# A change to a kernel

A Trainium2 kernel in Tile. Each change is traced through the code before it is run; then its result is given, and at the end why.

## The inputs

From the reference program:

~~~python
D_MODEL = 1024
BATCH = 1
SEQ = 256
DEPTH = 2
DEC_BATCH = 8
DEC_SEQ = 1
PAST_LEN = 1024
PAGE_SIZE = 128
N_EVEN = (DEPTH + 1) // 2
N_ODD = DEPTH // 2
S5_WIDTH = D_MODEL // 2
S5_GROUP = 16
S5_GROUPS = S5_WIDTH // S5_GROUP
S5_STATE = 64
SWA_HEADS = 8
SWA_KV_HEADS = 2
SWA_HEAD_DIM = 64
SWA_WIDTH = SWA_HEADS * SWA_HEAD_DIM
WINDOW = 128
SWA_BLOCK = WINDOW
D_IN_EVEN = S5_WIDTH + SWA_WIDTH + 2 * SWA_KV_HEADS * SWA_HEAD_DIM
D_MIX_EVEN = S5_WIDTH + SWA_WIDTH
SSD_INNER = 2 * D_MODEL
SSD_HEAD_DIM = 64
SSD_HEADS = SSD_INNER // SSD_HEAD_DIM
SSD_GROUPS = 4
SSD_STATE = 128
SSD_CONV = 4
SSD_CHUNK = 128
SSD_CONV_DIM = SSD_INNER + 2 * SSD_GROUPS * SSD_STATE
D_IN_ODD = SSD_INNER + SSD_CONV_DIM + SSD_HEADS
PEER_HEADS = 8
PEER_KEYS = 128
PEER_EXPERTS = PEER_KEYS * PEER_KEYS
PEER_DK = 256
PEER_TOPK = 16
PEER_BLOCK = 256
DN_ALPHA = (2 * DEPTH) ** 0.25
DN_BETA = (8 * DEPTH) ** -0.25
LN_EPS = 1e-5
RMS_EPS = 1e-5
NEG_INF = -1e30
~~~

The reference program's inputs, by name, type and shape:

~~~text
x_prompt: float32 [1, 256, 1024]
x_sample: float32 [8, 1, 1024]
state_s5_re: float32 [1, 8, 32, 64]
state_s5_im: float32 [1, 8, 32, 64]
cache_swa_k: float32 [1, 8, 128, 2, 64]
cache_swa_v: float32 [1, 8, 128, 2, 64]
state_ssd: float32 [1, 8, 32, 64, 128]
state_conv: float32 [1, 8, 3, 3072]
w_in_even: float32 [1, 1024, 1280]
s5_lambda_re: float32 [1, 32, 64]
s5_lambda_im: float32 [1, 32, 64]
s5_log_dt: float32 [1, 32]
s5_b_re: float32 [1, 32, 64, 16]
s5_b_im: float32 [1, 32, 64, 16]
s5_c_re: float32 [1, 32, 16, 64]
s5_c_im: float32 [1, 32, 16, 64]
s5_d: float32 [1, 512]
s5_w_glu: float32 [1, 512, 512]
swa_sinks: float32 [1, 8]
w_out_even: float32 [1, 1024, 1024]
w_in_odd: float32 [1, 1024, 5152]
ssd_conv_w: float32 [1, 4, 3072]
ssd_conv_b: float32 [1, 3072]
ssd_dt_bias: float32 [1, 32]
ssd_a_log: float32 [1, 32]
ssd_d: float32 [1, 32]
ssd_norm_w: float32 [1, 2048]
w_out_odd: float32 [1, 2048, 1024]
ln1_g: float32 [2, 1024]
ln1_b: float32 [2, 1024]
ln2_g: float32 [2, 1024]
ln2_b: float32 [2, 1024]
peer_w_q: float32 [2, 1024, 2048]
peer_k1: float32 [2, 8, 128, 128]
peer_k2: float32 [2, 8, 128, 128]
peer_u: float32 [2, 16384, 1024]
peer_v: float32 [2, 16384, 1024]
~~~

## The kernel

This version passes the check below. Parts that the changes do not touch are left out, as marked.

~~~python
from contextlib import ExitStack
import concourse.bass as bass
import concourse.tile as tile
from concourse import mybir
from concourse.bass import ts
F32 = mybir.dt.float32
F32R = mybir.dt.float32r
BF = mybir.dt.bfloat16
I32 = mybir.dt.int32
U32 = mybir.dt.uint32
AF = mybir.ActivationFunctionType
ALU = mybir.AluOpType
AX = mybir.AxisListType
PSUM = bass.MemoryType.PSUM
FP16 = mybir.dt.float16
T = 264
NP = 256
NS = 8
ALPHA = 2.0 ** 0.5
EPS = 1e-5
RU, RQ = 1.15, 1.0
SLICE = 32
WHOLE = -1
AHEAD = 2
class Stream:
    def __init__(self, k, pool):
        self.k, self.pool, self.todo, self.ready, self.n = k, pool, [], [], 0
    def add(self, blocks):
        self.todo += blocks
    def prep(self, ahead=AHEAD):
        while len(self.ready) <= ahead and self.todo:
            key, src, pool_share = self.todo.pop(0)
            k, p = self.k, self.pool
            if pool_share == WHOLE:
                w = p.tile([128, 1024], F32, name="wl", bufs=4)
# ... lines 36 to 38 left out
            w = p.tile([128, 1024], F32, name="wr", bufs=3)
            k.nc.sync.dma_start(w, src)
            hi = p.tile([128, 1024], F32R, name="wh", bufs=4)
            k.nc.scalar.activation(hi, w, AF.Copy)
            lo = p.tile([128, 1024], F32R, name="wl", bufs=4)
# ... lines 44 to 47 left out
    def take(self, key, prep=True):
        if prep:
            self.prep()
        got, hi, lo = self.ready.pop(0)
        assert got == key, (got, key)
        return hi, lo
class K:
    def __init__(self, tc, ins, outs, ctx):
        self.tc, self.nc, self.ins, self.outs, self.ctx = tc, tc.nc, ins, outs, ctx
        self.const = ctx.enter_context(tc.tile_pool(name="const", bufs=1))
        self.stream = Stream(self, ctx.enter_context(tc.tile_pool(name="wp", bufs=3)))
        self.act = ctx.enter_context(tc.tile_pool(name="actp", bufs=1))
        self.ps = ctx.enter_context(tc.tile_pool(name="ps", bufs=2, space=PSUM))
        nc = self.nc
        self.ident = self.const.tile([128, 128], F32, name="ident")
# ... lines 63 to 65 left out
        self.ones = self.const.tile([128, 128], F32, name="ones")
        nc.vector.memset(self.ones, 1.0)
        self.iota16 = self.const.tile([128, 16], FP16, name="iota16")
        nc.gpsimd.iota(self.iota16, pattern=[[1, 16]], base=0, channel_multiplier=0,
                       allow_small_or_imprecise_dtypes=True)
        self.rep = self.const.tile([128, NS], F32, name="rep")
        nc.vector.tensor_reduce(self.rep, self.ident.rearrange("p (q t) -> p t q", t=NS), axis=AX.X, op=ALU.add)
        two = self.const.tile([128, 2], F32, name="c15eps")
# ... lines 74 to 76 left out
        self.gb = self.const.tile([128, 4, 2, 8], F32, name="gb")
        self.junk = self.const.tile([128, 1], F32, name="junk")
    def split(self, x, pool, name):
        nc = self.nc
        hi = pool.tile(list(x.shape), F32R, name=name + "h")
        lo = pool.tile(list(x.shape), F32R, name=name + "l")
        nc.scalar.activation(hi, x, AF.Copy)
        nc.vector.tensor_sub(lo, x, hi)
        return hi, lo
    def warm(self, scratch, n):
        for _ in range(n):
            self.nc.tensor.matmul(scratch[:, 0:128], self.ones, self.ones, start=True, stop=True, skip_group_check=True)
    def mm3(self, out, wh, wl, xh, xl, first, last):
        mm = self.nc.tensor.matmul
        mm(out, wh, xh, start=first, stop=False, skip_group_check=True)
        mm(out, wh, xl, start=False, stop=False, skip_group_check=True)
        mm(out, wl, xh, start=False, stop=last, skip_group_check=True)
    def linear(self, nm, nk, name, xs, use, bg=None, m=0, ahead=1, x=None, pair=True):
        while m < nm:
            w = 2 if pair and m == 0 else 1
            ps = [self.ps.tile([128, 512], F32, name="pmm") for _ in range(w)]
# ... lines 98 to 115 left out
def topk_head(k, pool, x, v, iu):
    V = k.nc.vector
    P = x.shape[0]
    for s in range(2):
        tmp = pool.tile([128, 128], F32, name="tkt")
        V.max(v[:, s, 0:8], x[:, s])
        V.match_replace(tmp[:P], v[:, s, 0:8], x[:, s], -3e38)
        V.max_index(iu[:, s, 0:8], v[:, s, 0:8], x[:, s])
        V.max(v[:, s, 8:16], tmp[:P])
        V.max_index(iu[:, s, 8:16], v[:, s, 8:16], tmp[:P])
        yield 0.95
def topk_pairs(k, pool, v, iu, P, G):
    nc = k.nc
    blk = pool.tile([128, 4, 32 * G], F32, name="ohG" if G > 1 else "tk1", bufs=2 if G > 1 else 1)
# ... lines 130 to 133 left out
    cand = pool.tile([128, G, 65], F32, name="tkc")
# ... lines 135 to 146 left out
    for g in range(G):
        x = cand[:P, g, :]
        tmp = pool.tile([128, 128], F32, name="tkt")
# ... lines 150 to 155 left out
    z = pool.tile([128, G], F32, name="tkz")
# ... lines 157 to 163 left out
    sh, r, q, t = (pool.tile([128, n], I32, name="kk", bufs=4) for _ in range(4))
# ... lines 165 to 175 left out
    for s in range(2):
        oh = pool.tile([128, n, 16], FP16, name="ohB" if G > 1 else "tkt", bufs=2 if G > 1 else 1)
# ... lines 178 to 195 left out
    def __init__(self):
        self.q, self.credit, self.clock, self.events = [], 0.0, 0.0, []
    def add(self, gen):
        self.q.append(gen)
    def later(self, us, fn):
        self.events.append((self.clock + us, fn))
    def step(self):
        while self.events and self.events[0][0] <= self.clock:
            self.events.pop(0)[1]()
        c = next(self.q[0], None)
        if c is None:
            self.q.pop(0)
            return 0.0
        self.clock += c
        return c
    def spend(self, us):
        self.credit += us
        while self.q and self.credit > 0:
            self.credit -= self.step()
        if not self.q:
            self.credit = 0.0
            self.clock += us
            while self.events:
                self.events.pop(0)[1]()
    def finish(self, gen):
        while gen in self.q:
            self.step()
        self.credit = min(self.credit, 0.0)
def peer(k, layer, xh, xl, gb, out):
    tc, nc, ins = k.tc, k.nc, k.ins
    V = nc.vector
    bg, slow = Background(), Background()
    with ExitStack() as es:
        big = es.enter_context(tc.tile_pool(name=f"pbig{layer}", bufs=1))
        tk = es.enter_context(tc.tile_pool(name=f"ptk{layer}", bufs=1))
        yp = es.enter_context(tc.tile_pool(name=f"py{layer}", bufs=1, space=PSUM))
        pg = es.enter_context(tc.tile_pool(name=f"pg{layer}", bufs=2, space=PSUM))
        es.enter_context(tc.manual_schedule())
        Y = [yp.tile([128, 512], F32, name=f"Y{i}") for i in range(4)]
        sc = big.tile([128, 2, 8, 2, 128], F32, name="S", bufs=3)
        qC = tk.tile([128, 2, 2, 128], F32, name="ohG", bufs=2)
        nc.gpsimd.memset(qC, 0.0)
        pC = Y[0]
        best = tk.tile([128, 2, 512], F32, name="ohB", bufs=2)
        tv, ti = (v.rearrange("p (c h s r) -> p c h s r", c=2, h=8, s=2) for v in (best[:, 0], best[:, 1].bitcast(U32)))
        tvC = tk.tile([128, 1, 2, 16], F32, name="tvC")
        tiC = tk.tile([128, 1, 2, 16], U32, name="tiC")
        late = []
        kks, heads = [], [(h, s) for h in range(8) for s in range(2)]
        def fetch(queue):
            if heads:
                h, s = heads.pop(0)
                kks.append(tk.tile([128, 128], F32, name="kk", bufs=4))
                queue.dma_start(kks[-1], ins["k2" if s else "k1"][layer, :, h])
        for _ in range(2):
            fetch(nc.gpsimd)
        def q_use(m, p):
# ... lines 253 to 255 left out
            q = tk.tile([128, T], F32, name="ah" if s else "al", bufs=2)
# ... lines 257 to 265 left out
        def scores(h, s, kk, q):
            ps = pg.tile([128, 512], F32, name="pgen")
            for c in range(2):
                nc.tensor.matmul(ps[:, ts(c, 128)], q[:, ts(c, 128)], kk, start=True, stop=True,
                                 skip_group_check=True)
            nc.tensor.matmul(pC[:, ts(s, 128)], qC[:, s, h % 2], kk, start=h == 0 and s == 0, stop=h == 7,
                             skip_group_check=True)
            nc.scalar.activation(sc[:, :, h, s], ps[:, 0:256].rearrange("p (c k) -> p c k", c=2), AF.Copy)
            if s == 1:
                for c in range(2):
                    bg.add(topk_head(k, tk, sc[:, c, h], tv[:, c, h], ti[:, c, h]))
        iT = big.tile([128, 2, NP, 2], FP16, name="iT")
        gT = big.tile([128, 2, NP, 2], FP16, name="gT")
        def dense_routes():
            for c in range(2):
                yield from topk_pairs(k, tk, tv[:, c], ti[:, c], 128, 8)
                turn(c, *k.topk_out)
        def turn(c, res, gate):
            def transposes():
                p = pg.tile([128, 512], F32, name="pgen")
                for s in range(2):
                    nc.tensor.transpose(p[:, ts(s, 128)], res[:, s].rearrange("p g k -> p (g k)"), k.ident)
                nc.tensor.transpose(p[:, 256:384], gate.rearrange("p g k -> p (g k)"), k.ident)
                def copies():
                    V.tensor_copy(iT[:, :, ts(c, 128)], p[:, 0:256].rearrange("p (s t o) -> p s t o", s=2, o=1)
                                  .to_broadcast([128, 2, 128, 2]))
                    g = p[:, 256:384, None].to_broadcast([128, 128, 2])
                    V.tensor_copy(gT[:, 0, ts(c, 128)], g)
                    V.tensor_sub(gT[:, 1, ts(c, 128)], g, gT[:, 0, ts(c, 128)])
                bg.later(2.0, copies)
            bg.later(3.0, transposes)
        two = k.act.tile([128, 2112], F32, name="x")
# ... lines 298 to 300 left out
        def gathered():
# ... lines 302 to 304 left out
            idx = tk.tile([128, 8], I32, name="idx")
            gc = tk.tile([128, 8], F32, name="gc")
            for d in range(2):
                P, R = slice(64 * d, 64 * d + 64), slice(8 * d, 8 * d + 8)
                V.scalar_tensor_tensor(idx[P], res[P, 0, 0, R], 128.0, res[P, 1, 0, R], op0=ALU.mult, op1=ALU.add)
                V.tensor_copy(gc[P], gate[P, 0, R])
            xrep = tk.tile([128, 8, 16, NS], F32, name="grow", bufs=2)
            V.tensor_copy(xrep, xs[:, :, None].to_broadcast([128, 8, 16, NS]))
            yield 2.0
            for half in range(2):
                p = pg.tile([128, 512], F32, name="pgen")
# ... lines 316 to 320 left out
            h = tk.tile([128, 8], F32, name="hC")
            scr = tk.tile([128, 1024], BF, name="tkc")
            act = tk.tile([128, 8], F32, name="actC")
            def row(tab, c):
                u = tk.tile([128, 1024], F32, name="grow", bufs=2)
                nc.gpsimd.indirect_dma_start(out=u, out_offset=None, in_=ins[f"{tab}{layer}"],
                                             in_offset=bass.IndirectOffsetOnAxis(ap=idx[:, c:c + 1], axis=0))
                return u
# ... lines 329 to 344 left out
        S = {}
        def up(s, us, us2=0.0, then=None):
            S[s] = big.tile([128, SLICE, NP], F32, name="S", bufs=3)
            for e2 in range(0, SLICE, 2):
                p = k.ps.tile([128, 512], F32, name="pmm")
# ... lines 350 to 360 left out
        def weigh(pair):
# ... lines 362 to 365 left out
            def products():
                t0, B, AG, h = one.pop(0)
                p = pg.tile([128, 512], F32, name="pgen")
                for t in range(tb):
                    for g in range(2):
                        nc.tensor.matmul(p[:, t * n:(t + 1) * n], B[:, tb * h + t], AG[:, tb * h + t, g],
                                         start=g == 0 and t == 0, stop=g == 1 and t == tb - 1, skip_group_check=True)
                two.append((t0 + tb * h, p))
            def apply():
                t0, p = two.pop(0)
                v = p.rearrange("p (t i) -> p i t", t=tb)
                for i, s in enumerate(pair):
                    o = S[s][:, :, t0:t0 + tb]
                    V.tensor_tensor(o, o, v[:, i * SLICE:(i + 1) * SLICE], op=ALU.mult)
            def spread(v, n):
                return v.rearrange("p t (o b) -> p t o b", o=1).to_broadcast([128, nt, n // 2, 2])
            cols = lambda v: v.rearrange("p t (a b) -> p t a b", b=2)
            def onehot(out, s, i, n, tt):
                V.tensor_tensor(cols(out), iotah[:, i:i + n].rearrange("p (o a b) -> p o a b", o=1, b=2)
                                .to_broadcast([128, nt, n // 2, 2]), spread(iT[:, s, tt], n), op=ALU.is_equal)
            for t0 in range(0, NP, nt):
                tt = slice(t0, t0 + nt)
                B = tk.tile([128, nt, 128], FP16, name="ohB", bufs=2)
# ... lines 389 to 393 left out
                AG = tk.tile([128, nt, 2, n], FP16, name="ohG", bufs=2)
# ... lines 395 to 410 left out
        def part(s, e2):
            v = S[s][:, e2:e2 + 2]
            ah = tk.tile([128, 2, NP], F32R, name="ah", bufs=2)
            nc.scalar.activation(ah, v, AF.Copy)
            al = tk.tile([128, 2, NP], F32R, name="al", bufs=2)
            V.tensor_sub(al, v, ah)
            return ah, al
# ... lines 418 to 426 left out
                def row(d, i, wh, wl):
                    f, c = divmod(i, 2)
                    k.mm3(Y[i], ah[:, d, ts(c, 128)], al[:, d, ts(c, 128)], wh[:, ts(f, 512)], wl[:, ts(f, 512)],
                          e0 + d == 0, e0 + d == 127)
# ... lines 431 to 449 left out
        def residual():
            pc = pg.tile([128, 512], F32, name="pgen")
# ... lines 452 to 455 left out
            x = k.act.tile([128, 8, T], F32, name="x")
# ... lines 457 to 468 left out
        iotah = big.tile([128, 128], FP16, name="iotah")
# ... lines 470 to 479 left out
        def settle(g, s):
            def f():
                if g:
                    bg.finish(g)
                parts.append(part(s, 0))
            return f
# ... lines 486 to 498 left out
        def evacuate(i):
            flat[i] = tk.tile([128, 512], F32, name="ohB", bufs=2)
            nc.scalar.activation(flat[i], Y[i], AF.Copy)
        def upright(i):
            f, c = divmod(i, 2)
            p = k.ps.tile([128, 512], F32, name="pmm")
            for j in range(4):
                nc.tensor.transpose(p[:, ts(j, 128)], flat[i][:, ts(j, 128)], k.ident)
            o = box[0][:, 4 * f:4 * f + 4, ts(c, 128)]
            V.scalar_tensor_tensor(o, o, ALPHA, p.rearrange("p (j t) -> p j t", j=4), op0=ALU.mult, op1=ALU.add)
            if c:
                norms[0].wait += range(4 * f, 4 * f + 4)
        def total(i):
            evacuate(i)
            if i == 0:
                norms.append(Norm(k, box[0], gb, out))
                norms[0].start(pg.tile([128, 512], F32, name="pgen"))
            else:
                upright(i - 1)
            if i == 3:
                while norms[0].wait:
                    norms[0].feed()
                upright(3)
# ... lines 522 to 524 left out
        sq = big.tile([128, 9, T], F32, name="S", bufs=3)
        return (x, *norm.finish(pg.tile([128, 512], F32, name="pgen"), lambda j: sq[:, j]))
class Norm:
    def __init__(self, k, x, gb, out=None):
        self.k, self.x, self.gb, self.out, self.wait = k, x, gb, out, []
    def start(self, total):
        self.total = total[:, :T]
    def feed(self):
        j = self.wait.pop(0)
        self.k.nc.tensor.matmul(self.total, self.k.ones, self.x[:, j], start=j == 0, stop=j == 7, skip_group_check=True)
    def done(self, j):
        self.wait.append(j)
        if len(self.wait) > 2:
            self.feed()
    def finish(self, squares, tmp):
        k, x, gb = self.k, self.x, self.gb
        nc, V, Act = k.nc, k.nc.vector, k.nc.scalar.activation
# ... lines 542 to 544 left out
        for j in range(8):
            V.scalar_tensor_tensor(x[:, j], self.total, -1.0 / 1024, x[:, j], op0=ALU.mult, op1=ALU.add)
            sq = tmp(j)
            Act(sq, x[:, j], AF.Square)
            nc.tensor.matmul(squares[:, :T], k.ones, sq, start=j == 0, stop=j == 7, skip_group_check=True)
        if self.out is None:
            k.warm(self.total, 16)
        rstd = tmp(8)
        Act(rstd, squares[:, :T], AF.Sqrt, bias=k.eps, scale=1.0 / 1024)
        V.reciprocal(rstd, rstd)
        if self.out is None:
            xh = k.act.tile([128, 8, T], F32R, name="xh")
            xl = k.act.tile([128, 8, T], F32R, name="xl")
        scale = lambda j: V.scalar_tensor_tensor(x[:, j], x[:, j], gb[:, 0, j:j + 1], rstd, op0=ALU.mult, op1=ALU.mult)
        scale(0)
        for j in range(8):
            if self.out is None:
# ... lines 562 to 566 left out
            if j < 7:
                scale(j + 1)
            if self.out is None:
                V.scalar_tensor_tensor(xl[:, j], x[:, j], gb[:, 1, j:j + 1], xh[:, j], op0=ALU.add, op1=ALU.subtract)
        return (xh, xl) if self.out is None else (None, None)
TWO_PI = (6.28125, 1.9340515136718750e-03, 1.2556659145e-06)
MAGIC = 12582912.0
PI_IN = 3.1415925
SB = 128
TAB_AT = (0, 2, 2, 5, 4, 2, 3, 2, 2, 2)
STEPS = 0
TURN = 2
TAB0 = 4
FL = {5: 2, 6: 2, 7: 2, 8: 0, 3: 1}
SEQ = "FBFFFAAFSBFFFBBFFAFBAFSSBSABFBSFAFBSBFFFBFFAFFBPBASASFFHGF"
LEVELS = 8
class S5:
    def __init__(self, k, pool, pb, pg, proj):
        self.k, self.pool, self.pb, self.pg, self.proj = k, pool, pb, pg, proj
        nc, ins = k.nc, k.ins
        self.par = pool.tile([128, 3, 16], F32, name="s5par")
        nc.scalar.dma_start(self.par, ins["s5par"])
        big = pool.tile([128, 1796], F32, name="s5in")
# ... lines 590 to 594 left out
        self.lev = pool.tile([128, LEVELS], F32, name="s5lev")
# ... lines 596 to 598 left out
        self.hs = pool.tile([128, 2, 16, NS], F32, name="hs")
        self.hp = pool.tile([128, 2, 16], F32, name="hp")
        self.y = pool.tile([128, 4, T], F32, name="gel")
        self.tab = pool.tile([128, 2, 16, SB], F32, name="s5tab")
        nc.gpsimd.memset(self.tab[:, 0, :, 0:1], 1.0)
        nc.gpsimd.memset(self.tab[:, 1, :, 0:1], 0.0)
        self.z = pool.tile([128, 2, 16, 32], F32, name="sc0")
        nc.gpsimd.memset(self.z, 0.0)
    def angles(self):
        k, pool = self.k, self.pool
        nc, V, Act = k.nc, k.nc.vector, k.nc.scalar.activation
        lr, li, dt = self.par[:, 0], self.par[:, 1], self.par[:, 2]
        w = self.w = pool.tile([128, 7, 16], F32, name="s5w")
# ... lines 612 to 617 left out
        ang = pool.tile([128, 2, LEVELS, 16], F32, name="s5ang")
        u = pool.tile([128, LEVELS, 16], F32, name="s5u")
# ... lines 620 to 622 left out
        V.tensor_scalar(u, th, 0.15915494309189535, MAGIC, op0=ALU.mult, op1=ALU.add)
# ... lines 624 to 626 left out
        V.tensor_scalar(u, th, 1.5707964, None, op0=ALU.is_gt)
        V.tensor_scalar(co, th, 1.5707963267948966, None, op0=ALU.add)
# ... lines 629 to 633 left out
    def inputs(self):
        k, pool, w = self.k, self.pool, self.w
        nc, V, G, Act = k.nc, k.nc.vector, k.nc.gpsimd, k.nc.scalar.activation
# ... lines 637 to 644 left out
        ab = self.ab = pool.tile([128, 2, 16], F32, name="s5ab")
        both = lambda l: (self.rad[:, None].to_broadcast([128, 2, 16]), self.cs[:, :, l])
        V.tensor_tensor(ab, *both(0), op=ALU.mult)
        nr = pool.tile([128, 16], F32, name="s5nr")
# ... lines 649 to 657 left out
        cy = self.cy = pool.tile([128, 3, 16], F32, name="s5cy")
# ... lines 659 to 661 left out
        bt = pool.tile([128, 4, 2, T], F32, name="pl", bufs=2)
# ... lines 663 to 665 left out
        for s in range(2):
            for g in range(2):
                P = slice(64 * g, 64 * g + 64)
                G.tensor_tensor(z[P, s, :, 16 * g:16 * g + 16], bt[2 * s][P], bt[2 * s + 1][P],
                                op=ALU.add if s else ALU.subtract)
    def turn(self):
        k = self.k
        self.bbT = self.pool.tile([128, 2, 4, 128], F32, name="s5bbT")
        for s in range(2):
            p = self.pg.tile([128, 512], F32, name="pgen")
            for jj in range(4):
                k.nc.tensor.transpose(p[:, ts(jj, 128)], self.z[:, s, 4 * jj:4 * jj + 4].rearrange("p j c -> p (j c)"),
                                      k.ident)
            k.nc.scalar.activation(self.bbT[:, s], p.rearrange("p (j c) -> p j c", j=4), AF.Copy)
    def steps(self):
        k, pool = self.k, self.pool
        G, Act = k.nc.gpsimd, k.nc.scalar.activation
        dec = self.dec = pool.tile([128, 16, SB], F32, name="s5dec")
        Act(dec, self.rad[:, :, None].to_broadcast([128, 16, SB]), AF.Copy)
        G.memset(dec[:, :, 0:1], 0.0)
        ah = self.ah = pool.tile([128, 2, 16, NS], F32, name="s5ah")
        t = pool.tile([128, 2, 16, NS], F32, name="s5aht")
        A = [self.ab[:, s, :, None].to_broadcast([128, 16, NS]) for s in range(2)]
# ... lines 689 to 694 left out
        self.cn = pool.tile([128, 2, 16, 32], F32, name="s5cn")
        Act(self.cn, self.c, AF.Copy, scale=-1.0)
        dD = self.dD = pool.tile([128, 4, 128], F32, name="s5dD")
        G.tensor_tensor(dD, k.ident[:, None].to_broadcast([128, 4, 128]), self.dsk[:, :, None].to_broadcast([128, 4, 128]),
                        op=ALU.mult)
    def table(self):
        k, pool = self.k, self.pool
        V = k.nc.vector
        tab = self.tab
        V.tensor_copy(tab[:, :, :, 1], self.cs[:, :, 0])
        t = pool.tile([128, 4, 2, T], F32, name="pl", bufs=2).rearrange("p a b t -> p (a b t)")[:, 0:2048]
# ... lines 706 to 720 left out
    def drive(self, u):
        mm = self.k.nc.tensor.matmul
        jj, h = divmod(u, 2)
        self.bu = [self.pb.tile([128, 2, 512], F32, name=f"pbu{s}") for s in range(2)]
        for s in range(2):
            for i in range(2):
                R = slice(32 * (2 * h + i), 32 * (2 * h + i) + 32)
                mm(self.bu[s][:, i, 0:T], self.bbT[R, s, jj], self.proj[R, jj], start=True, stop=True,
                   skip_group_check=True)
    def tabs(self, u, w):
        return self.tab[:, w, 2 * u:2 * u + 2, None].to_broadcast([128, 2, 2, SB])
    def turned(self, u):
        k, pool = self.k, self.pool
        V, G = k.nc.vector, k.nc.gpsimd
        rot = pool.tile([128, 2, 2, 2, SB], F32, name="rot", bufs=2)
        mul = pool.tile([128, 2, 2, 2, SB], F32, name="mul", bufs=2)
# ... lines 737 to 739 left out
        V.tensor_tensor(r[0], b[0], cos, op=ALU.mult)
# ... lines 741 to 743 left out
        V.tensor_tensor(r[1], b[1], cos, op=ALU.mult)
# ... lines 745 to 749 left out
    def scan(self, u, h):
        rot, r = self.rot[u]
        V, G = self.k.nc.vector, self.k.nc.gpsimd
# ... lines 753 to 757 left out
        if h == 0:
            g, o = rot[:, 0, :, :, SB - 1], rot[:, 1, :, :, 0]
            t = self.pool.tile([128, 2, 2, 2], F32, name="s5t", bufs=2)
# ... lines 761 to 765 left out
    def states(self, u):
        k, pool = self.k, self.pool
        V, G, Act = k.nc.vector, k.nc.gpsimd, k.nc.scalar.activation
        rot, r = self.rot.pop(u)
        j = slice(2 * u, 2 * u + 2)
        pl = pool.tile([128, 4, 2, T], F32, name="pl", bufs=2)
# ... lines 772 to 778 left out
    def read(self, u):
# ... lines 780 to 782 left out
        if h == 0:
            self.out = self.pg.tile([128, 512], F32, name="pgen")
            mm(self.out[:, 0:T], self.dD[:, jj], self.proj[:, jj], start=True, stop=False, skip_group_check=True)
        for v, (c, n) in enumerate(((self.c[:, 0], T), (self.cn[:, 0], NP), (self.cn[:, 1], T), (self.cn[:, 1], NP))):
            for i in range(2):
                R = slice(32 * (2 * h + i), 32 * (2 * h + i) + 32)
                mm(self.out[R, 0:n], c[:, 2 * u + i], pl[:, v, i, 0:n], start=False, stop=v == 3 and h == 1,
                   skip_group_check=True)
        return self.out if h else None
def even_mixer(k, x, norm, mixed):
    tc, nc, ins, outs = k.tc, k.nc, k.ins, k.outs
    V, G, Act = nc.vector, nc.gpsimd, nc.scalar.activation
    U, KK, VV, Q = 0, 4, 5, 6
    with ExitStack() as es:
        pool = es.enter_context(tc.tile_pool(name="ev", bufs=1))
        pb = es.enter_context(tc.tile_pool(name="evpb", bufs=1, space=PSUM))
        pg = es.enter_context(tc.tile_pool(name="evpg", bufs=2, space=PSUM))
        es.enter_context(tc.manual_schedule())
        gen = lambda: pg.tile([128, 512], F32, name="pgen")
        proj = pool.tile([128, 10, T], F32, name="proj")
        s5 = S5(k, pool, pb, pg, proj)
        kT, vT = proj[:, KK], proj[:, VV]
        att = pool.tile([128, 394], F32, name="att")
        dist, sinks, sdist, ssink = att[:, 0:256], att[:, 256:264], att[0:64, 264:392], att[0:64, 392:393]
        KT = pool.tile([128, NS, 128], F32, name="KT")
        VS = pool.tile([128, NS, 128], F32, name="VS")
        qb = pool.tile([128, NS * 64], F32, name="qb")
        vn = pool.tile([128, 2, 128], F32, name="vn")
        G.memset(qb, 0.0)
        def load_x(i):
            j = slice(4 * i, 4 * i + 4)
            nc.sync.dma_start(x[:, j], ins["x"][:, j])
        def values():
            p = gen()
            for c in range(2):
                nc.tensor.transpose(p[:, ts(c, 128)], vT[:, ts(c, 128)], k.ident)
            nc.tensor.transpose(p[:NS, 256:384], vT[:, NP:T], k.ident)
            Act(vn, p[:, 0:256].rearrange("p (c d) -> p c d", c=2), AF.Copy)
            vs = pool.tile([NS, 128], F32, name="vs")
            Act(vs, p[:NS, 256:384], AF.Copy)
            nc.scalar.dma_start(VS[127:128], vs)
            G.tensor_copy(KT[:, :, 127:128], kT[:, NP:T, None])
        def soft(sc, P, H, sk):
            m = pool.tile([128, 4, 8], F32, name="swm", bufs=3)
            mx, den, es_, _ = (m[:P, i, :H] for i in range(4))
            V.tensor_reduce(mx, sc, axis=AX.X, op=ALU.max)
            V.tensor_tensor(mx, mx, sk, op=ALU.max)
            V.tensor_sub(es_, sk, mx)
            V.tensor_scalar(mx, mx, -1.0, None, op0=ALU.mult)
            yield
            Act(es_, es_, AF.Exp)
            for h in range(H):
                Act(sc[:, h], sc[:, h], AF.Exp, bias=mx[:, h:h + 1], accum_out=den[:, h:h + 1])
            yield
            V.tensor_add(den, den, es_)
            V.reciprocal(den, den)
            yield
            for h in range(H):
                Act(sc[:, h], sc[:, h], AF.Copy, scale=den[:, h:h + 1])
            yield
        def window(blk):
            nk = 1 + blk
            n = 128 * nk
            sc = pool.tile([128, 8, n], F32, name=f"sc{blk}")
            hb = 4 // nk
            for g in range(2):
                for r0 in range(0, 4, hb):
                    p = k.ps.tile([128, 512], F32, name="pmm")
                    R = slice(64 * g, 64 * g + 64)
                    for i in range(hb):
                        nc.tensor.matmul(p[:, i * n:(i + 1) * n], proj[R, Q + r0 + i, ts(blk, 128)], kT[R, 0:n],
                                         start=True, stop=True, skip_group_check=True)
                    for i in range(hb):
                        h = 4 * g + r0 + i
                        V.scalar_tensor_tensor(sc[:, h], dist[:, 256 - n:], -(2.0 ** -(h + 1)), p[:, i * n:(i + 1) * n],
                                               op0=ALU.mult, op1=ALU.add)
                    yield
            yield from soft(sc, 128, 8, sinks)
            PT = pool.tile([128, 2, nk, 4, 128], F32, name=f"PT{blk}")
            for g in range(2):
                for c in range(nk):
                    p = k.ps.tile([128, 512], F32, name="pmm")
                    for r in range(4):
                        nc.tensor.transpose(p[:, ts(r, 128)], sc[:, 4 * g + r, ts(c, 128)], k.ident)
                    Act(PT[:, g, c], p.rearrange("p (r q) -> p r q", r=4), AF.Copy)
                    yield
            p = k.ps.tile([128, 512], F32, name="pmm")
            for g in range(2):
                for c in range(nk):
                    nc.tensor.matmul(p[64 * g:64 * g + 64], vn[:, c, 64 * g:64 * g + 64],
                                     PT[:, g, c].rearrange("p r q -> p (r q)"), start=c == 0, stop=c == nk - 1,
                                     skip_group_check=True)
            Act(mix[:, 0:4, ts(blk, 128)], p.rearrange("p (r q) -> p r q", r=4), AF.Copy)
            yield
        def single():
            for h in range(8):
                r, g = divmod(h, 2)
                R = slice(64 * g, 64 * g + 64)
                G.tensor_copy(qb[R, h:h + 72 * 7 + 1:72], proj[R, Q + r, NP:T])
            yield
            p = k.ps.tile([128, 512], F32, name="pmm")
            for b in range(NS):
                nc.tensor.matmul(p[:64, 0:128], qb[:, ts(b, 64)], KT[:, b], start=b == 0, stop=b == NS - 1)
            ss = pool.tile([64, 1, 128], F32, name="ss")
# ... lines 887 to 889 left out
            p = k.ps.tile([128, 512], F32, name="pmm")
            nc.tensor.transpose(p[:, 0:64], ss[:, 0], k.ident[:64, :64])
            sT = pool.tile([128, 64], F32, name="sT")
            Act(sT, p[:, 0:64], AF.Copy)
            yield
            p = k.ps.tile([128, 512], F32, name="pmm")
            for b in range(NS):
                for g in range(2):
                    nc.tensor.matmul(p[64 * g:64 * g + 64, b * 4:b * 4 + 4], VS[:, b, 64 * g:64 * g + 64],
                                     sT[:, b * 8 + g:b * 8 + 8:2], start=True, stop=True, skip_group_check=True)
            Act(mix[:, 0:4, NP:T], p[:, 0:32].rearrange("p (b r) -> p r b", b=NS), AF.Copy)
            yield
# ... lines 902 to 916 left out
        def use(m, p):
            Act(proj[:, m], p[:, :T], AF.Copy, scale=0.125 if m >= Q else 1.0)
            if m == STEPS:
                s5.steps()
# ... lines 921 to 924 left out
            for _ in range(TAB_AT[m]):
# ... lines 926 to 951 left out
        g = s5.y
        k.linear(10, 8, "wie", None, use, x=x, pair=False)
        for _ in tab:
            pass
        mix = k.act.tile([128, 8, T], F32, name="xh")
        nc.sync.dma_start(outs["p_k"], kT[:, 128:256])
        nc.sync.dma_start(outs["p_v"], vT[:, 128:256])
        nc.sync.dma_start(outs["s_k"], KT)
        nc.sync.dma_start(outs["s_v"], VS)
        def gelu(j):
            Act(g[:, j], g[:, j], AF.Gelu_apprx_tanh)
        def half(a):
            for j in range(4 * a, 4 * a + 4):
                for p, (_, w) in zip(po, wo):
                    nc.tensor.matmul(p[:, :T], w[:, ts(j, 128)], mix[:, j], start=j == 0, stop=j == 7,
                                     skip_group_check=True)
        gens = {"F": flow, "A": window(0), "B": window(1), "S": single()}
        for c in SEQ:
            if c == "P":
                k.stream.prep(3)
            elif c == "H":
                wg, wo = ([k.stream.take((nm, i), False) for i in range(2)] for nm in ("wglu", "woe"))
                po = [k.ps.tile([128, 512], F32, name="pmm") for _ in range(2)]
                half(0)
# ... lines 976 to 982 left out
        pgl = [pb.tile([128, 2, 512], F32, name=f"pbu{s}") for s in range(2)]
        for j in range(4):
            for m in range(4):
                nc.tensor.matmul(pgl[m // 2][:, m % 2, 0:T], wg[m // 2][1][:, ts(m % 2 * 4 + j, 128)], g[:, j],
                                 start=j == 0, stop=j == 3, skip_group_check=True)
        for m in range(4):
            w = pool.tile([128, 2, T], F32, name="hh", bufs=2)[:, 0]
            Act(w, pgl[m // 2][:, m % 2, 0:T], AF.Tanh, scale=0.5)
            V.scalar_tensor_tensor(w, w, 1.0, g[:, m], op0=ALU.add, op1=ALU.mult)
            Act(mix[:, 4 + m], w, AF.Copy, scale=0.5)
        nc.sync.dma_start(outs["p_s5"], s5.hp)
        nc.sync.dma_start(outs["s_s5"], s5.hs)
        norm.start(gen())
        def woe_use(m, p):
            mixed(m, p)
            norm.done(m)
# ... lines 999 to 1004 left out
        def tmp(j):
            if j == 8:
                return pool.tile([128, T], F32, name="std")
            if j % 2 == 0:
                pairs.append(pool.tile([128, 2, T], F32, name="hh", bufs=2))
            return pairs[-1][:, j % 2]
        return norm.finish(gen(), tmp)
START = (2, 4, 6, 7, 8, 10, 12, 13, 15, 17, 18, 20, 21, 24, 25, 26)
SAMPLES = (0, 0, 1, 3, 3, 3, 4, 6, 9, 10, 12, 14, 16, 19, 21, 23, 25, 28, 30, 31, 31)
LAST = 29
ORDER = "STUWRK"
ST_ACT = (5, 7, 10, 12)
SEG_ACT = (0, 1, 2, 3, 4, 6, 9, 12, 13, 14)
WIO_POOL = "01011122022202020222020002220222020202022"
WOO_POOL = "0010010010000110"
def odd_mixer(k, xh, xl, norm, mixed):
    tc, nc, ins, outs = k.tc, k.nc, k.ins, k.outs
    V = nc.vector
    Act = nc.scalar.activation
    with ExitStack() as es:
        pool = es.enter_context(tc.tile_pool(name="od", bufs=1))
        pg = es.enter_context(tc.tile_pool(name="odpg", bufs=5, space=PSUM))
        p1 = es.enter_context(tc.tile_pool(name="odp1", bufs=1, space=PSUM))
        es.enter_context(tc.manual_schedule())
        gen = lambda: pg.tile([128, 512], F32, name="pgen")
        odd = pool.tile([128, 154], F32, name="oddpar")
# ... lines 1031 to 1034 left out
        hist = pool.tile([128, 4, 24, NS], F32, name="hist")
        nc.gpsimd.dma_start(hist[:, 0:3], ins["conv0"])
        identr = pool.tile([64, 32], F32R, name="identr")
        for i in (0, 32):
            V.tensor_copy(identr[i:i + 32], k.ident[i:i + 32, i:i + 32])
        sel = lambda n, r: identr[:32 + n, r:r + 1].to_broadcast([32 + n, 128])
        sdr = pool.tile([32 + NS, 2, 512], F32R, name="sdr")
        past = pool.tile([128, 128], F32, name="past")
        nc.gpsimd.affine_select(out=past, in_=k.ones, pattern=[[1, 128]], compare_op=ALU.is_ge, fill=0.0, base=0,
                                channel_multiplier=-1)
        xbc = pool.tile([128, 24, T], F32, name="xbc")
        szs = pool.tile([128, 16, NS], F32, name="szs")
        pc = pool.tile([128, 24, 3], F32, name="pc")
        dt = pool.tile([32, T], F32, name="dt")
        acs = pool.tile([32, 2, T], F32, name="acs")
        acr = pool.tile([64, NP], F32R, name="acr")
        dec8 = pool.tile([32, 8], F32, name="dec8")
        nat = pool.tile([128, 3, 2, 32], F32, name="nat")
        snat = pool.tile([NS, 32], F32, name="snat")
        bc = pool.tile([128, 10, 32], F32, name="bc")
        Bn = pool.tile([128, 2, 4, 128], F32, name="Bn")
        cb = pool.tile([128, 2, 4, 128], F32, name="cb")
        sqa = pool.tile([128, T], F32, name="sqa")
        Cd = pool.tile([128, 4, NS * NS], F32, name="Cd")
        ys = pool.tile([128, 16, NS], F32, name="ys")
        sqs = pool.tile([128, 16, NS], F32, name="sqs")
        ysw = pool.tile([128, 16, NS], F32, name="ysw")
        acs_v = acs[:, 0]
        def softplus(p):
            w = pool.tile([32, 5, T], F32, name="yl")
            x, e, z, z2, o = (w[:, i] for i in range(5))
            V.tensor_scalar(x, p[:32, :T], hp[:, 0:1], None, op0=ALU.add)
            Act(e, x, AF.Abs)
            Act(e, e, AF.Exp, scale=-1.0)
            Act(hp[:, 1:2], hp[:, 1:2], AF.Exp)
            yield
# ... lines 1071 to 1091 left out
            dg = pool.tile([32, 10, 32], F32, name="yh")
            for c in range(2):
                nc.gpsimd.tensor_tensor(dg[:, c], acs_v[:, 128 * c + 127:128 * c + 128].to_broadcast([32, 32]),
                                        k.ident[:32, 0:32], op=ALU.mult)
            nc.gpsimd.tensor_tensor(dg[:, 2:10], dec8[:, :, None].to_broadcast([32, 8, 32]),
                                    k.ident[:32, None, 0:32].to_broadcast([32, 8, 32]), op=ALU.mult)
            yield
            V.tensor_sub(acr[32:64], acs_v[:, 0:NP], acr[0:32])
            yield
            p = gen()
            for c in range(2):
                nc.tensor.transpose(p[:, c * 32:c * 32 + 32], acs_v[:, ts(c, 128)], k.ident[:32, :32])
                nc.tensor.transpose(p[:, 64 + c * 32:96 + c * 32], dt[:, ts(c, 128)], k.ident[:32, :32])
            nc.tensor.transpose(p[:NS, 128:160], dt[:, NP:T], k.ident[:32, :32])
            q = gen()
            nc.tensor.matmul(q[:, 0:320], k.ones[:32, :], dg.rearrange("p a b -> p (a b)"), start=True, stop=True)
# ... lines 1108 to 1117 left out
        for j in range(0, 8, 2):
            nc.gpsimd.tensor_tensor(norm.x[:, j:j + 2], xh[:, j:j + 2], xl[:, j:j + 2], op=ALU.add)
        raws = [pool.tile([128, 3 + NP], F32, name=f"raw{i}") for i in range(2)]
        for raw in raws:
            nc.gpsimd.memset(raw[:, 0:3], 0.0)
        def conv(i, p):
            raw = raws[i % 2]
            y = pool.tile([128, T], F32, name="cy", bufs=3)[:, 0:NP]
            Act(raw[:, 3:], p[:, 0:NP], AF.Copy)
            Act(hist[:, 3, i], p[:, NP:T], AF.Copy)
            Act(y, raw[:, 0:NP], AF.Identity, scale=cw[:, i, 0:1], bias=cw[:, i, 4:5])
            nc.gpsimd.tensor_copy(pc[:, i], raw[:, NP:NP + 3])
            act_queue()
# ... lines 1131 to 1135 left out
            if i % 4 == 3:
                j = slice(i - 3, i + 1)
                sy = pool.tile([128, 2, 4, NS], F32, name="sy", bufs=2)
                w = lambda t: cw[:, j, t:t + 1].to_broadcast([128, 4, NS])
                G = nc.gpsimd
# ... lines 1141 to 1146 left out
        def act_queue():
            for f in exps:
                f()
            exps.clear()
            for o, y in silus:
                Act(o, y, AF.Tanh)
        def finish_silus():
            for o, y in silus:
                V.scalar_tensor_tensor(o, o, 1.0, y, op0=ALU.add, op1=ALU.mult)
            silus.clear()
            silus.extend(slow)
            slow.clear()
        def groups():
            for c in range(2):
                p = gen()
                q = gen()
                for g in range(4):
                    nc.tensor.transpose(p[:, ts(g, 128)], xbc[:, 16 + g, ts(c, 128)], k.ident)
                    nc.tensor.matmul(q[:, ts(g, 128)], xbc[:, 16 + g, ts(c, 128)], xbc[:, 20 + g, ts(c, 128)],
                                     start=True, stop=True, skip_group_check=True)
                Act(Bn[:, c], p.rearrange("p (g n) -> p g n", g=4), AF.Copy)
                V.tensor_tensor(cb[:, c], q.rearrange("p (g n) -> p g n", g=4),
                                past[:, None].to_broadcast([128, 4, 128]), op=ALU.mult)
        st = [dict() for _ in range(16)]
        y_parts = []
        def turns(n):
            p, q = gen(), gen()
            for c in range(2):
                nc.tensor.transpose(p[:, ts(c, 128)], xbc[:, n, ts(c, 128)], k.ident)
            for i in range(2):
                nc.tensor.matmul(q[:, ts(i, 256)], sel(32, 2 * n + i), acr, start=i == 0, stop=i == 1,
                                 skip_group_check=True)
            dx = pool.tile([128, 2, 128], F32, name="dx", bufs=4)
            ddx = pool.tile([128, 2, 128], F32, name="ddx", bufs=3)
            seg = pool.tile([128, 2, 2, 128], F32, name="seg", bufs=4)
            ea = pool.tile([128, 2, 128], F32, name="ea", bufs=4)
# ... lines 1183 to 1191 left out
            def exp():
                if n in SEG_ACT:
                    for i, c in ic:
                        Act(seg[:, i, c], q[:, 256 * i + 128 * c:256 * i + 128 * c + 128], AF.Relu, scale=-1.0,
                            bias=nat[:, 0, c, 2 * n + i:2 * n + i + 1])
                Act(ea, q.rearrange("p (i c t) -> p i c t", i=2, c=2)[:, :, 1], AF.Exp)
                Act(seg, seg, AF.Exp, scale=-1.0 if n in SEG_ACT else 1.0)
            exps.append(exp)
            st[n].update(dx=dx, ddx=ddx, seg=seg, ea=ea)
        def states(n):
            p = gen()
            for c in range(2):
                nc.tensor.matmul(p[:, ts(c, 128)], Bn[:, c, n // 4], st[n]["ddx"][:, c], start=True, stop=True,
                                 skip_group_check=True)
            St = pool.tile([128, 128], F32, name="St", bufs=3)
            if n in ST_ACT:
# ... lines 1208 to 1210 left out
            Sf = pool.tile([128, 128], F32, name="Sf", bufs=2)
# ... lines 1212 to 1216 left out
        def weights(n):
            g, s = n // 4, st[n]
            V.tensor_tensor(s["seg"], s["seg"], cb[:, None, :, g].to_broadcast([128, 2, 2, 128]), op=ALU.mult)
            nc.gpsimd.tensor_tensor(s["ea"], s["ea"], xbc[:, 20 + g, None, 128:256].to_broadcast([128, 2, 128]),
                                    op=ALU.mult)
        def sums(n):
            s = st[n]
            py = gen()
            for i in range(2):
                R = slice(64 * i, 64 * i + 64)
                nc.tensor.matmul(py[R, 0:128], s["dx"][:, 0, R], s["seg"][:, i, 0], start=True, stop=True,
                                 skip_group_check=True)
                nc.tensor.matmul(py[R, 128:256], s["dx"][:, 1, R], s["seg"][:, i, 1], start=True, stop=False,
                                 skip_group_check=True)
                nc.tensor.matmul(py[R, 128:256], s["St"][:, R], s["ea"][:, i], start=False, stop=True,
                                 skip_group_check=True)
            s["py"] = py
        def skip(n):
            y = xbc[:, n, 0:NP]
            V.scalar_tensor_tensor(y, y, dsk[:, 0, n:n + 1], st[n]["py"][:, 0:NP], op0=ALU.mult, op1=ALU.add)
        def gate(n):
            y = xbc[:, n, 0:NP]
            V.tensor_mul(y, y, st[n]["z"][:, 0:NP])
        def gated(n):
            y, w = xbc[:, n, 0:NP], dsk[:, 1, n:n + 1]
            yh, yl = y_parts
            Act(yh[:, n, 0:NP], y, AF.Copy, scale=w)
            if n == 0:
                Act(sqa[:, 0:NP], y, AF.Square, scale=0.5)
            else:
                sq = pool.tile([128, NP], F32, name="sq", bufs=2)
                Act(sq, y, AF.Square, scale=0.5)
                nc.gpsimd.tensor_tensor(sqa[:, 0:NP], sqa[:, 0:NP], sq, op=ALU.add)
            V.scalar_tensor_tensor(yl[:, n, 0:NP], y, w, yh[:, n, 0:NP], op0=ALU.mult, op1=ALU.subtract)
        def sample_gate(a, b):
            yh, yl = y_parts
            o, q, w, z = ys[:, a:b], sqs[:, a:b], ysw[:, a:b], szs[:, a:b]
            V.tensor_mul(w, w, z)
            Act(yh[:, a:b, NP:T], w, AF.Copy)
            V.tensor_mul(o, o, z)
            V.tensor_sub(yl[:, a:b, NP:T], w, yh[:, a:b, NP:T])
            Act(q, o, AF.Square, scale=0.5)
        sdx = {}
        def sample_x(g):
            p = gen()
            for i in range(4):
                nc.tensor.transpose(p[:NS, ts(i, 128)], xbc[:, 4 * g + i, NP:T], k.ident)
            sd = pool.tile([NS, 512], F32, name="sd")
            V.tensor_tensor(sd.rearrange("b (h p) -> b h p", h=8), p[:NS].rearrange("b (h p) -> b h p", h=8),
                            snat[:, 8 * g:8 * g + 8, None].to_broadcast([NS, 8, 64]), op=ALU.mult)
            h = sdx[g] = sdr[:, g % 2]
            Act(h[:NS], sd, AF.Copy)
            V.tensor_sub(h[32:], sd, h[:NS])
        def state_in(g, b):
            S = pool.tile([128, 512], F32, name="S", bufs=6)
            nc.sync.dma_start(S, ins["ssd0"][:, b, ts(g, 512)])
            return S
        def decay(g, b, S):
            nc.gpsimd.tensor_tensor(S.rearrange("n (h p) -> n h p", h=8), S.rearrange("n (h p) -> n h p", h=8),
                                    bc[:, 2 + b, 8 * g:8 * g + 8, None].to_broadcast([128, 8, 64]), op=ALU.mult)
        def update(g, b, S):
            p = gen()
            nc.tensor.matmul(p, sel(NS, b), sdx[g], start=True, stop=True)
            V.scalar_tensor_tensor(S, p, xbc[:, 16 + g, NP + b:NP + b + 1], S, op0=ALU.mult, op1=ALU.add)
        pys = []
        def read(g, b, S):
            nc.sync.dma_start(outs["s_ssd"][:, b, ts(g, 512)], S)
            if b == 0:
                pys.append(p1.tile([128, 512], F32, name="pys"))
            nc.tensor.matmul(pys[-1][:NS], Cd[:, g, b * NS:(b + 1) * NS], S, start=b == 0, stop=b == NS - 1,
                             skip_group_check=True)
            if b == NS - 1:
                y = pool.tile([NS, 512], F32, name="sd")
                Act(y, pys[-1][:NS], AF.Copy)
                turned.append((g, y))
        def turn_back(g, y):
            p = gen()
            for i in range(4):
                nc.tensor.transpose(p[:, ts(i, NS)], y[:, ts(i, 128)], k.ident[:NS, :NS])
            V.tensor_copy(ys[:, 4 * g:4 * g + 4], p[:, 0:4 * NS].rearrange("p (i t) -> p i t", i=4))
        U = [(g, b) for g in range(4) for b in range(NS)]
# ... lines 1298 to 1321 left out
        head, left = [], set(range(16))
# ... lines 1323 to 1355 left out
        def use(m, p):
# ... lines 1357 to 1363 left out
            else:
                z = pool.tile([128, 2, T], F32, name="zt", bufs=2)
# ... lines 1366 to 1373 left out
            if m == 10:
                groups()
                V.tensor_scalar(dsk[:, 1], dsk[:, 1], 0.5, None, op0=ALU.mult)
                y_parts.extend(pool.tile([128, 16, T], F32R, name=nm) for nm in ("yh", "yl"))
# ... lines 1378 to 1386 left out
        rstd = pool.tile([128, T], F32, name="S", bufs=6)
        def woo_use(m, p):
            if m == 0:
                pm = gen()
                nc.tensor.matmul(pm[:, 0:T], k.ones, sqa, start=True, stop=True)
                Act(rstd, pm[:, :T], AF.Sqrt, bias=k.eps, scale=1.0 / 2048)
                V.reciprocal(rstd, rstd)
                norm.start(gen())
            mixed(m, p, rstd)
            norm.done(m)
        k.linear(8, 16, "woo", lambda j: (yh[:, j], yl[:, j]), woo_use, pair=False)
        tmp = lambda j: pool.tile([128, T], F32, name="S" if j % 2 == 0 else "cy", bufs=6 if j % 2 == 0 else 3)
        return norm.finish(gen(), tmp)
def share(c):
    return WHOLE if c == "2" else int(c)
def even_blocks(ins):
    return [((n, i), ins[n][i], WHOLE) for n, m in (("wie", 10), ("wglu", 2), ("woe", 8)) for i in range(m)]
def odd_blocks(ins):
    return ([(("wio", i), ins["wio"][i], share(WIO_POOL[i])) for i in range(41)] +
            [(("woo", i), ins["woo"][i], share(WOO_POOL[i])) for i in range(16)])
def peer_blocks(ins, layer):
    ups = lambda s, n: [((f"ut{layer}", e), ins[f"ut{layer}"][e], n) for e in range(s * SLICE, (s + 1) * SLICE)]
    downs = lambda s, n: [((f"v{layer}", e), ins[f"v{layer}"][e * 128:(e + 1) * 128, :], n)
                          for e in range(s * SLICE, (s + 1) * SLICE)]
    return (ups(0, 3) + ups(1, 0) + ups(2, 0) + downs(0, 0) + ups(3, 0) + downs(1, 0) + downs(2, 0) + downs(3, 3))
def trunk(tc, ins, outs):
    nc = tc.nc
    with ExitStack() as ctx:
        k = K(tc, ins, outs, ctx)
        x = k.act.tile([128, 8, T], F32, name="x")
        gb = k.gb
        def add_even(m, p):
            nc.vector.scalar_tensor_tensor(x[:, m], x[:, m], ALPHA, p[:, :T], op0=ALU.mult, op1=ALU.add)
        def add_odd(m, p, rstd):
            nc.vector.tensor_tensor(p[:, :T], p[:, :T], rstd, op=ALU.mult)
            nc.vector.scalar_tensor_tensor(x[:, m], x[:, m], ALPHA, p[:, :T], op0=ALU.mult, op1=ALU.add)
        st = k.stream
        for layer in range(2):
            if layer == 0:
                st.add(even_blocks(ins))
            else:
                st.add(odd_blocks(ins))
            st.add([((f"wq{layer}", i), ins["wq"][layer, i], 2) for i in range(16)])
            st.add(peer_blocks(ins, layer))
        for layer in range(2):
            norm = Norm(k, x, gb[:, 2 * layer])
            if layer == 0:
                xh, xl = even_mixer(k, x, norm, add_even)
            else:
                xh, xl = odd_mixer(k, xh, xl, norm, add_odd)
            x, xh, xl = peer(k, layer, xh, xl, gb[:, 2 * layer + 1], outs["y"] if layer else None)
def layout(inp):
# ... lines 1439 to 1470 left out
    dist = (q + 128 - j).astype(np.float32)
# ... lines 1472 to 1475 left out
    att[:64, 264:392] = np.tile(-slope[:, None] * (127 - np.arange(128, dtype=np.float32)), (NS, 1))
    att[:64, 392] = np.tile(a["swa_sinks"][0][heads], NS)
# ... lines 1478 to 1501 left out
OUTS = {
# ... lines 1503 to 1507 left out
def kernel(**inputs):
# ... lines 1509 to 1513 left out
    ins = {n[3:]: nc.dram_tensor(n, v.shape, mybir.dt.from_np(v.dtype), kind="ExternalInput").ap()
           for n, v in arrays.items()}
    outs = {n: nc.dram_tensor(f"out_{n}", s, F32, kind="ExternalOutput").ap() for n, s in OUTS.items()}
# ... lines 1517 to 1538 left out
~~~

## The check

Each version is built for the chip and then run in the instruction-level simulator with its race detector on. The run must end, and the outputs must be finite and agree with the reference within bounds. A version can fail by a data race, a semaphore race, a deadlock, NaN or inf, wrong values, a read of memory that it has not written, or a refusal by the build. The simulator fills memory that was never written with NaN and refuses most reads of bytes that still belong to an earlier tile. Tile gives a tile its slot at its first write; tiles of one tag take their slots in the order in which the code first writes them, while other ready work may be reordered; a deadlock over slots is found when the kernel is built.

## Change 1, to the kernel above

~~~diff
--- before.py
+++ after.py
@@ -804,6 +804,7 @@
         kT, vT = proj[:, KK], proj[:, VV]
         att = pool.tile([128, 394], F32, name="att")
         dist, sinks, sdist, ssink = att[:, 0:256], att[:, 256:264], att[0:64, 264:392], att[0:64, 392:393]
+        slopes = pool.tile([128, 8, 128], F32, name="slopes")
         KT = pool.tile([128, NS, 128], F32, name="KT")
         VS = pool.tile([128, NS, 128], F32, name="VS")
         qb = pool.tile([128, NS * 64], F32, name="qb")
@@ -849,13 +850,14 @@
                 for r0 in range(0, 4, hb):
                     p = k.ps.tile([128, 512], F32, name="pmm")
                     R = slice(64 * g, 64 * g + 64)
+                    h = 4 * g + r0
                     for i in range(hb):
-                        nc.tensor.matmul(p[:, i * n:(i + 1) * n], proj[R, Q + r0 + i, ts(blk, 128)], kT[R, 0:n],
-                                         start=True, stop=True, skip_group_check=True)
-                    for i in range(hb):
-                        h = 4 * g + r0 + i
-                        V.scalar_tensor_tensor(sc[:, h], dist[:, 256 - n:], -(2.0 ** -(h + 1)), p[:, i * n:(i + 1) * n],
-                                               op0=ALU.mult, op1=ALU.add)
+                        o = p[:, i * n:(i + 1) * n]
+                        nc.tensor.matmul(o, slopes[:, h + i], dist[:, 256 - n:], start=True, stop=False,
+                                         skip_group_check=True)
+                        nc.tensor.matmul(o, proj[R, Q + r0 + i, ts(blk, 128)], kT[R, 0:n], start=False, stop=True,
+                                         skip_group_check=True)
+                    Act(sc[:, h:h + hb], p.rearrange("p (i n) -> p i n", i=hb), AF.Copy)
                     yield
             yield from soft(sc, 128, 8, sinks)
             PT = pool.tile([128, 2, nk, 4, 128], F32, name=f"PT{blk}")
@@ -922,6 +924,8 @@
                 s5.turn()
             if m == VV:
                 values()
+            if m < 8:
+                Act(slopes[:, m], k.ident, AF.Copy, scale=-(2.0 ** -(m + 1)))
             for _ in range(TAB_AT[m]):
                 next(tab, 0)
             if m == 8:
~~~

### Trace

1. The diff, hunk by hunk.
- Hunk 1: a new SBUF tile `slopes`, [128, 8, 128] F32, tag "slopes", in pool "ev" (bufs=1), 4096 bytes per partition.
- Hunk 2: in `window`, each head's slice `o` of the "pmm" PSUM tile now gets two matmuls, `slopes[:, h + i]` against `dist`, then q against `kT`. The VectorE `scalar_tensor_tensor` per head is replaced by one ScalarE copy into `sc[:, h:h + hb]`.
- Hunk 3: in `use`, for m = 0..7, ScalarE writes `slopes[:, m]` as `k.ident` times `-(2.0 ** -(m + 1))`.

2. Space. Pool "ev" grows by 8·128·4 = 4096 bytes per partition. Does it fit? Printed tags of "ev": proj 10560, att 1576, KT, VS 4096 each, qb 2048, vn 1024, s5in 7184, gel 4224, s5tab 16384, sc0 4096, pl 2×8448, s5bbT 4096, s5dec 8192, s5cn 4096, s5dD 2048, rot and mul 2×4096 each, sc1 8192, PT0 4096, PT1 8192, hh 2×2112: 131704 bytes, about 129 KiB. Pool "wp" holds wr 3, wh 4, wl 4 slots of 4 KiB, 44 KiB. Pool "actp" holds x, xh, xl at 8448 each, about 25 KiB. The sum is near 198 KiB, and small tiles (hs, s5ah, s5aht, ang, std, vs, ss, sT, swm, const) add roughly 8 KiB. That approaches the roughly 208 KiB usable per partition, so the byte sum follows.

3. Byte sum. Large "ev" tags 131704; "wp" 45056; "actp" 25344; subtotal 202104. Small "ev" tags: s5par 192, s5lev 32, hs 1024, hp 128, s5w 448, s5ang 1024, s5u 512, s5ab 128, s5nr 64, s5cy 192, s5ah 1024, s5aht 1024, s5t 2×32, vs 512, swm 3×128, ss 512, sT 256, std 1056: 8576. Pool "const": ident 512, ones 512, iota16 32, rep 32, c15eps 32, gb 256, junk 32: 1408. Total before the change 212088; with `slopes` 216184. The figure of 208 KiB is 212992 bytes; the active size is 229376. The printed allocations of the passing version leave 904 bytes under 212992 if every tag holds its slots for the life of the pool.

4. Does that total have to be resident at once? The passing code shares tags to save room in this pool: `self.z` uses name "sc0", the tag of `sc{blk}` for blk 0, and `table` and `inputs` borrow "pl". Such reuse indicates that each tag costs its own slots and that room is short. The new tag "slopes" borrows nothing. Lines of `__init__`, `angles`, `inputs`, `linear` and `even_mixer` are left out and can only add tiles, which would shrink the 904 bytes further; that the sum lands just below the limit fits a pool tuned to the limit, but a more generous budget from `kernel`, whose lines are left out, cannot be excluded. On the printed lines, 216184 exceeds 212992 by 3192 bytes. The Trainium skill, "SBUF — State Buffer", gives 224 KiB active less 16 KiB of descriptor scratch when that scratch is reserved, and this kernel issues GpSimd DMAs (`nc.gpsimd.dma_start`, `indirect_dma_start`).

5. Who writes `slopes` before the first read? `k.linear(10, 8, "wie", None, use, x=x, pair=False)` calls `use` for m = 0..9, so `if m < 8` covers slices 0..7, all 128 partitions and columns. The generators `window(0)` and `window(1)` advance only in `for c in SEQ`, after `linear`. Reads use h + i: blk 0 has hb = 4, r0 = 0, h = 0 or 4, i = 0..3; blk 1 has hb = 2, r0 = 0, 2, h = 0, 2, 4, 6, i = 0..1. The largest index is 7. Every read slice has a writer earlier in the trace.

6. Arithmetic. The matmul gives lhsT transposed times rhs; `slopes[:, h]` is diagonal, so the output is slope·`dist[q, j]`, the same term as the removed instruction. Shapes: lhsT [128, 128], rhs [128, n], output [128, n], both operands F32 in SBUF. The mask value in `dist` is set in left-out lines of `layout`; an infinite value would give NaN against the zeros of the diagonal, and this cannot be read off. A finite value times a power of two survives.

7. Written-bits in the bank. Blk 0, g = 0: i = 0 starts on columns 0:128, clearing the bank's bits on all four quadrants, and sets its own; the q·k matmul with `start=False` adds. For i = 1 the start clears the bits again, leaving head 0's finished data in place; columns 128:256 are written and then added to. The same holds through i = 3. Blk 1: columns 0:256, then 256:512. Each group closes before the next opens, so no partial sum is overwritten. The copy reads hb·n = 512 columns, all written.

8. Neighbours on TensorE. The new matmul uses rows 0:128; the next uses `proj[R, ...]` and `kT[R, 0:n]`, 64 rows, at row 0 for g = 0 and row 64 for g = 1, into the same bank. Is that a write from different row tiles into one bank? The Trainium skill, "PSUM — Partial Sum Buffer", forbids simultaneous access by different row tiles, measured for tiles of one tiling mode. Here the 64-row matmul occupies rows that the 128-row matmul also occupies, so the two are not disjoint tiles that run side by side. Two 64-row matmuls in one "pmm" tile always share the same R. How the detector treats a mix of tile sizes the Trainium skill does not say; `read` in `S5` follows a full-height `mm(self.out[:, 0:T], ...)` with others, which changes the column tile only. A small risk stays here.

9. The removed VectorE instruction carried the waits on the matmul and on the `att` load, and the write of `sc`. Now the matmul reads `dist` and the ScalarE copy reads `p` and writes `sc`, all tracked tile accesses; `soft` then reads `sc` on VectorE after the ScalarE write. For blk 0 the first write of `sc` takes tag "sc0" after `turn` has read `self.z`, which precedes in the trace. The "pmm" slots are released by the copy, traced before `yield`. No cycle forms.

10. Weighing. Indices, accumulation and ordering close at `if m < 8` and at the per-head `start=True`/`start=False` pairing. The space sum does not close: 212088 bytes before, 216184 after, against 212992. That fault would be met at build time, before any run and on every schedule, so it ranks above the possible bank conflict of step 8. It depends on the budget being 208 KiB with tags held per pool. The forecast is a refusal by the build for lack of SBUF space.

Verdict before the run: the build refuses it (chance of passing: 30 in 100).

### Result

The version was refused by the build.

~~~text
ValueError: Not enough space for pool "ev" with 141.03125 kb per partition, max_allocated=0 in MemoryType.SB. There was 137.71875 kb per partition left
  Pool allocated at kernel.py:797
  line 1522, in kernel: trunk(tc, ins, outs)
  line 1418, in trunk: with ExitStack() as ctx:
~~~

## Trying a fix

Steps 3, 4 and 10 found it: `slopes` adds its own 4 KiB tag. Pool "ev" asks for 141.03125 kb against 137.71875 left, 3.3125 kb over. The repair lends `slopes` the 8 KiB slot of "PT1", unused until window(1) has read its last slope.

~~~diff
--- before.py
+++ after.py
@@ -805,5 +805,5 @@
         att = pool.tile([128, 394], F32, name="att")
         dist, sinks, sdist, ssink = att[:, 0:256], att[:, 256:264], att[0:64, 264:392], att[0:64, 392:393]
-        slopes = pool.tile([128, 8, 128], F32, name="slopes")
+        slopes = pool.tile([128, 8, 128], F32, name="PT1")
         KT = pool.tile([128, NS, 128], F32, name="KT")
         VS = pool.tile([128, NS, 128], F32, name="VS")
~~~

The pool falls back to 137.03125 kb, 0.6875 kb under the limit. `SEQ` takes both score steps of "A" before the second "B", and `window(1)` writes `PT1` only after its four score steps and `soft`, so every read of `slopes` precedes the slot's next owner. What remains is a left-out borrower of "PT1", an infinite mask in `dist`, or the mix of row heights in one bank; each seems unlikely. Chance of passing: 85 in 100.

The patched version passed the check.

The run confirms that `slopes` fits in the "PT1" slot and that the checker accepts the paired matmuls; the patched version was not run on a chip. The patch cures the fault for the check: the extra tag is gone. It gives up no part of the change: the writes of `PT1` already follow the scores of `window(1)` through `soft`, and `SEQ` puts both score steps of `window(0)` before the second one of `window(1)`. The forecast's "left-out borrower of "PT1"" and its infinite mask in `dist` were guesses at left-out lines.

## Why change 1 failed

The rule comes from the message: a pool's whole size, every tag counted at once (for tiles placed without `offset=`), must fit in what the earlier pools leave. Before the change "ev" took 140320 bytes: the 140280 of the printed tags, with `att` padded from 1576 to 1600 and `s5in` from 7184 to 7200. The 704 bytes then spare protected these lines; a new tag of 4096 could not fit.

On a chip. The build refuses this version, so no program exists and nothing reaches a chip.

The trace in hindsight. Steps 3 and 4 decided it; their sums 131704 and 8576 recount correctly. Step 3, "leave 904 bytes", is false: with padding the same tags leave 864 under 212992, and the message leaves 704. Step 4, "by 3192 bytes", is a correct subtraction but not the shortfall, which is 3392 bytes; step 10 carries the same totals. Of the 200-byte gap, 40 is padding of `att` and `s5in`; 160 is not explained by printed lines. Step 4 also guessed at the left-out lines of "ev" and at the budget in `kernel`: the pool's size in the message matches the printed tags, padded, so the left-out lines add no further tag to "ev", while the total budget is not given. Step 6 left the mask in `layout` open. The patched version keeps the matmul pairs of steps 6 to 8, so the checker accepts them.

To carry over. When a change adds a tag to an SBUF pool, enlarges the largest tile of a tag or raises its `bufs`, add up in bytes the largest tile of every tag times its `bufs`, with padding (for tiles placed without `offset=`), over all SBUF pools open together with it, those opened later while it is still open included, and compare the largest such sum with the usable SBUF per partition.
